# Start-up load order, split input load, earlier first shift products, and regrouped window-attention mask products

A Trainium2 kernel in raw Bass, reviewed for correctness before it was run.

## The reference

~~~python
import math
import jax
import jax.numpy as jnp
from jax import lax
import numpy as np
D_MODEL = 1024
BATCH = 1
SEQ = 256
DEPTH = 2
GRID_W = 64
CTX_LEN = 256
QBLK = 128
EPS = 1e-6
NEG_INF = -1e30
ROPE_DIM = 64
ROPE_BASE = 10000.0
N_MOD = 9
FFN_DIM = 2816
FFN_RES = 0.5
N_BRANCH = 3
DIFF_D = 64
DIFF_HEADS = D_MODEL // (2 * DIFF_D)
DIFF_V = 2 * DIFF_D
WIN_HEAD_DIM = 64
WIN_Q_HEADS = D_MODEL // WIN_HEAD_DIM
WIN_KV_HEADS = WIN_Q_HEADS // 4
WIN_GROUP = WIN_Q_HEADS // WIN_KV_HEADS
WINDOW = 128
WIN_SCALE = WIN_HEAD_DIM ** -0.5
MLA_HEADS = D_MODEL // 128
MLA_Q_RANK = 384
MLA_KV_RANK = 256
MLA_NOPE = 128
MLA_ROPE = ROPE_DIM
MLA_V = 128
MLA_SCALE = (MLA_NOPE + MLA_ROPE) ** -0.5
MIX_SPLITS = (
    DIFF_HEADS * 2 * DIFF_D,
    DIFF_HEADS * 2 * DIFF_D,
    DIFF_HEADS * DIFF_V,
    WIN_Q_HEADS * WIN_HEAD_DIM,
    WIN_KV_HEADS * WIN_HEAD_DIM,
    WIN_KV_HEADS * WIN_HEAD_DIM,
    MLA_Q_RANK,
    MLA_KV_RANK,
    MLA_ROPE,
    N_BRANCH * D_MODEL,
)
MIX_IN = sum(MIX_SPLITS)
MIX_CUTS = tuple(int(v) for v in np.cumsum(MIX_SPLITS)[:-1])
kernel_name = 'hybrid_diffusion_parallel_branch_block'
def rms_norm(x, g):
    xf = x.astype(jnp.float32)
    y = xf * lax.rsqrt(jnp.mean(xf * xf, axis=-1, keepdims=True) + EPS)
    return (y * g.astype(jnp.float32)).astype(x.dtype)
def modulate(x, shift, scale):
    return x * (1 + scale) + shift
def swiglu(x, w_in, w_out):
    a, b = jnp.split(x @ w_in, 2, axis=-1)
    return (jax.nn.silu(a) * b) @ w_out
def ffn_sublayer(t, shift, scale, gate, g_pre, g_post, w_in, w_out):
    y = swiglu(modulate(rms_norm(t, g_pre), shift, scale), w_in, w_out)
    return t + FFN_RES * gate * rms_norm(y, g_post)
def axial_rope_tables(n):
    rows = n // GRID_W
    row = jnp.repeat(jnp.arange(rows), GRID_W).astype(jnp.float32)
    col = jnp.tile(jnp.arange(GRID_W), rows).astype(jnp.float32)
    quarter = ROPE_DIM // 4
    inv_freq = 1.0 / (ROPE_BASE ** (jnp.arange(quarter, dtype=jnp.float32) / quarter))
    ang_r = row[:, None] * inv_freq
    ang_c = col[:, None] * inv_freq
    return (jnp.cos(ang_r), jnp.sin(ang_r), jnp.cos(ang_c), jnp.sin(ang_c))
def apply_rope2d(x, tabs):
    cr, sr, cc, sc = (t.reshape((1, t.shape[0]) + (1,) * (x.ndim - 3) + (t.shape[1],)) for t in tabs)
    xf = x.astype(jnp.float32)
    r1, r2, c1, c2 = jnp.split(xf, 4, axis=-1)
    out = jnp.concatenate([r1 * cr - r2 * sr, r2 * cr + r1 * sr,
                           c1 * cc - c2 * sc, c2 * cc + c1 * sc], axis=-1)
    return out.astype(x.dtype)
def maybe_rope(t, tabs):
    return t if tabs is None else apply_rope2d(t, tabs)
def project(hm, w_in):
    return jnp.split(hm @ w_in, MIX_CUTS, axis=-1)
def mixer_kv(parts, kv_norm_g, w_ukv, tabs):
    B, N = parts[0].shape[:2]
    a_k = maybe_rope(parts[1].reshape(B, N, DIFF_HEADS, 2, DIFF_D), tabs)
    a_v = parts[2].reshape(B, N, DIFF_HEADS, DIFF_V)
    b_k = maybe_rope(parts[4].reshape(B, N, WIN_KV_HEADS, WIN_HEAD_DIM), tabs)
    b_v = parts[5].reshape(B, N, WIN_KV_HEADS, WIN_HEAD_DIM)
    kv = (rms_norm(parts[7], kv_norm_g) @ w_ukv).reshape(B, N, MLA_HEADS, MLA_NOPE + MLA_V)
    c_kr = maybe_rope(parts[8], tabs)
    return (a_k, a_v, b_k, b_v, kv[..., :MLA_NOPE], c_kr, kv[..., MLA_NOPE:])
def mixer_q(parts, q_norm_g, w_uq, tabs):
    B, N = parts[0].shape[:2]
    a_q = maybe_rope(parts[0].reshape(B, N, DIFF_HEADS, 2, DIFF_D), tabs)
    b_q = maybe_rope(parts[3].reshape(B, N, WIN_KV_HEADS, WIN_GROUP, WIN_HEAD_DIM), tabs)
    q = (rms_norm(parts[6], q_norm_g) @ w_uq).reshape(B, N, MLA_HEADS, MLA_NOPE + MLA_ROPE)
    return (a_q, b_q, q[..., :MLA_NOPE], maybe_rope(q[..., MLA_NOPE:], tabs))
def diff_attend(q, k, v, lam):
    s = jnp.einsum('bqhnd,bkhnd->bhnqk', q, k, preferred_element_type=jnp.float32) / math.sqrt(DIFF_D)
    p = jax.nn.softmax(s, axis=-1)
    a = p[:, :, 0] - lam * p[:, :, 1]
    return jnp.einsum('bhqk,bkhe->bqhe', a.astype(v.dtype), v)
def sink_attend(q, segments, sink):
    B, Q = q.shape[:2]
    scores = []
    for k, v, mask in segments:
        s = jnp.einsum('bqhgd,bkhd->bhgqk', q, k, preferred_element_type=jnp.float32) * WIN_SCALE
        scores.append(s if mask is None else jnp.where(mask, s, NEG_INF))
    sink_col = jnp.broadcast_to(sink.astype(jnp.float32).reshape(1, WIN_KV_HEADS, WIN_GROUP, 1, 1),
                                (B, WIN_KV_HEADS, WIN_GROUP, Q, 1))
    p = jax.nn.softmax(jnp.concatenate(scores + [sink_col], axis=-1), axis=-1)
    outs = []
    start = 0
    for k, v, _ in segments:
        n = k.shape[1]
        outs.append(jnp.einsum('bhgqk,bkhd->bqhgd', p[..., start:start + n].astype(v.dtype), v))
        start += n
    return sum(outs[1:], outs[0])
def mla_attend(q_nope, q_rope, k_nope, k_rope, v):
    s = (jnp.einsum('bqhd,bkhd->bhqk', q_nope, k_nope, preferred_element_type=jnp.float32)
         + jnp.einsum('bqhr,bkr->bhqk', q_rope, k_rope, preferred_element_type=jnp.float32)) * MLA_SCALE
    p = jax.nn.softmax(s, axis=-1)
    return jnp.einsum('bhqk,bkhd->bqhd', p.astype(v.dtype), v)
def sweep_query_blocks(attend, qs, extra=()):
    S = qs[0].shape[1]
    nblk = S // QBLK
    blocks = tuple(jnp.moveaxis(q.reshape((q.shape[0], nblk, QBLK) + q.shape[2:]), 1, 0) for q in qs)
    out = lax.map(lambda xs: attend(*xs), blocks + tuple(extra))
    out = jnp.moveaxis(out, 0, 1)
    return out.reshape((out.shape[0], S) + out.shape[3:])
def band_blocks(t):
    B, S = t.shape[:2]
    nblk = S // QBLK
    tp = jnp.pad(t, [(0, 0), (QBLK, QBLK)] + [(0, 0)] * (t.ndim - 2))
    tp = tp.reshape((B, nblk + 2, QBLK) + t.shape[2:])
    band = jnp.concatenate([tp[:, :-2], tp[:, 1:-1], tp[:, 2:]], axis=2)
    return jnp.moveaxis(band, 1, 0)
def mix_latent(q, kv_lat, kv_ctx, lam, sink, band_mask, key_valid):
    a_q, b_q, c_qn, c_qr = q
    a_k, a_v, b_k, b_v, c_kn, c_kr, c_v = kv_lat
    ca_k, ca_v, cb_k, cb_v, cc_kn, cc_kr, cc_v = kv_ctx
    cat = lambda u, w: jnp.concatenate([u, w], axis=1)
    ka, va = cat(a_k, ca_k), cat(a_v, ca_v)
    ya = sweep_query_blocks(lambda qb: diff_attend(qb, ka, va, lam), (a_q,))
    yb = sweep_query_blocks(
        lambda qb, kb, vb, kvd: sink_attend(qb, ((kb, vb, band_mask & kvd[None, :]), (cb_k, cb_v, None)), sink),
        (b_q,), (band_blocks(b_k), band_blocks(b_v), key_valid))
    kn, kr, vc = cat(c_kn, cc_kn), cat(c_kr, cc_kr), cat(c_v, cc_v)
    yc = sweep_query_blocks(lambda qn, qr: mla_attend(qn, qr, kn, kr, vc), (c_qn, c_qr))
    return ya, yb, yc
def mix_context(q, kv_ctx, lam, sink):
    a_q, b_q, c_qn, c_qr = q
    a_k, a_v, b_k, b_v, c_kn, c_kr, c_v = kv_ctx
    ya = diff_attend(a_q, a_k, a_v, lam)
    yb = sink_attend(b_q, ((b_k, b_v, None),), sink)
    yc = mla_attend(c_qn, c_qr, c_kn, c_kr, c_v)
    return ya, yb, yc
def merge_branches(ya, yb, yc, gates, subln_g, lambda_init, branch_w, w_out):
    B, N = ya.shape[:2]
    ya = (rms_norm(ya, subln_g) * (1.0 - lambda_init)).reshape(B, N, DIFF_HEADS * DIFF_V)
    yb = yb.reshape(B, N, WIN_Q_HEADS * WIN_HEAD_DIM)
    yc = yc.reshape(B, N, MLA_HEADS * MLA_V)
    ga, gb, gc = jnp.split(jax.nn.sigmoid(gates), N_BRANCH, axis=-1)
    merged = ga * (ya @ branch_w[0]) + gb * (yb @ branch_w[1]) + gc * (yc @ branch_w[2])
    return merged @ w_out
def setup_inputs(seed: int = 0) -> dict:
    key = jax.random.key(seed)
    ks = jax.random.split(key, 19)
    nrm = lambda k, shape, scale: scale * jax.random.normal(k, shape, jnp.float32)
    return {
        'x': nrm(ks[0], (BATCH, SEQ, D_MODEL), 1.0),
        'c': nrm(ks[1], (BATCH, D_MODEL), 1.0),
        'ctx': nrm(ks[2], (BATCH, CTX_LEN, D_MODEL), 1.0),
        'c_ctx': nrm(ks[3], (D_MODEL,), 1.0),
        'ada_w': nrm(ks[4], (DEPTH, D_MODEL, N_MOD * D_MODEL), 0.3 * D_MODEL ** -0.5),
        'ada_b': nrm(ks[5], (DEPTH, N_MOD * D_MODEL), 0.02),
        'norm_g': 1.0 + nrm(ks[6], (DEPTH, 6, D_MODEL), 0.02),
        'ffn_w_in': nrm(ks[7], (DEPTH, 2, D_MODEL, 2 * FFN_DIM), D_MODEL ** -0.5),
        'ffn_w_out': nrm(ks[8], (DEPTH, 2, FFN_DIM, D_MODEL), FFN_DIM ** -0.5),
        'mix_w_in': nrm(ks[9], (DEPTH, D_MODEL, MIX_IN), D_MODEL ** -0.5),
        'diff_lambda': nrm(ks[10], (DEPTH, 4, DIFF_D), 0.1),
        'diff_subln_g': 1.0 + nrm(ks[11], (DEPTH, DIFF_V), 0.02),
        'win_sink': nrm(ks[12], (DEPTH, WIN_Q_HEADS), 0.5),
        'mla_q_norm_g': 1.0 + nrm(ks[13], (DEPTH, MLA_Q_RANK), 0.02),
        'mla_kv_norm_g': 1.0 + nrm(ks[14], (DEPTH, MLA_KV_RANK), 0.02),
        'mla_w_uq': nrm(ks[15], (DEPTH, MLA_Q_RANK, MLA_HEADS * (MLA_NOPE + MLA_ROPE)), MLA_Q_RANK ** -0.5),
        'mla_w_ukv': nrm(ks[16], (DEPTH, MLA_KV_RANK, MLA_HEADS * (MLA_NOPE + MLA_V)), MLA_KV_RANK ** -0.5),
        'branch_w': nrm(ks[17], (DEPTH, N_BRANCH, D_MODEL, D_MODEL), D_MODEL ** -0.5),
        'mix_w_out': nrm(ks[18], (DEPTH, D_MODEL, D_MODEL), D_MODEL ** -0.5),
    }
def reference(x, c, ctx, c_ctx, ada_w, ada_b, norm_g, ffn_w_in, ffn_w_out, mix_w_in,
              diff_lambda, diff_subln_g, win_sink, mla_q_norm_g, mla_kv_norm_g,
              mla_w_uq, mla_w_ukv, branch_w, mix_w_out):
    B, S, _ = x.shape
    tabs = axial_rope_tables(S)
    nblk = S // QBLK
    qq = jnp.arange(QBLK)[:, None]
    kk = jnp.arange(3 * QBLK)[None, :]
    band_mask = jnp.abs(kk - QBLK - qq) <= WINDOW
    kpos = jnp.arange(nblk)[:, None] * QBLK - QBLK + kk
    key_valid = (kpos >= 0) & (kpos < S)
    silu_c = jax.nn.silu(c)[:, None, :]
    silu_cc = jax.nn.silu(c_ctx)
    h = ctx
    for l in range(DEPTH):
        last = l == DEPTH - 1
        lambda_init = 0.8 - 0.6 * math.exp(-0.3 * l)
        mx = jnp.split(silu_c @ ada_w[l] + ada_b[l], N_MOD, axis=-1)
        mc = jnp.split(silu_cc @ ada_w[l] + ada_b[l], N_MOD, axis=-1)
        g = norm_g[l]
        dl = diff_lambda[l].astype(jnp.float32)
        lam = jnp.exp(jnp.sum(dl[0] * dl[1])) - jnp.exp(jnp.sum(dl[2] * dl[3])) + lambda_init
        x = ffn_sublayer(x, mx[0], mx[1], mx[2], g[0], g[1], ffn_w_in[l, 0], ffn_w_out[l, 0])
        h = ffn_sublayer(h, mc[0], mc[1], mc[2], g[0], g[1], ffn_w_in[l, 0], ffn_w_out[l, 0])
        px = project(modulate(rms_norm(x, g[2]), mx[3], mx[4]), mix_w_in[l])
        pc = project(modulate(rms_norm(h, g[2]), mc[3], mc[4]), mix_w_in[l])
        kv_x = mixer_kv(px, mla_kv_norm_g[l], mla_w_ukv[l], tabs)
        kv_c = mixer_kv(pc, mla_kv_norm_g[l], mla_w_ukv[l], None)
        q_x = mixer_q(px, mla_q_norm_g[l], mla_w_uq[l], tabs)
        ya, yb, yc = mix_latent(q_x, kv_x, kv_c, lam, win_sink[l], band_mask, key_valid)
        y = merge_branches(ya, yb, yc, px[9], diff_subln_g[l], lambda_init, branch_w[l], mix_w_out[l])
        x = x + mx[5] * rms_norm(y, g[3])
        if not last:
            q_c = mixer_q(pc, mla_q_norm_g[l], mla_w_uq[l], None)
            ca, cb, cc = mix_context(q_c, kv_c, lam, win_sink[l])
            yh = merge_branches(ca, cb, cc, pc[9], diff_subln_g[l], lambda_init, branch_w[l], mix_w_out[l])
            h = h + mc[5] * rms_norm(yh, g[3])
            h = ffn_sublayer(h, mc[6], mc[7], mc[8], g[4], g[5], ffn_w_in[l, 1], ffn_w_out[l, 1])
        x = ffn_sublayer(x, mx[6], mx[7], mx[8], g[4], g[5], ffn_w_in[l, 1], ffn_w_out[l, 1])
    return x
_drawn_inputs = setup_inputs
def setup_inputs(seed=0):
    import zlib
    import numpy as np
    out = dict(_drawn_inputs(seed))
    spreads = {}
    factors = {'norm_g': 5.389,
     'diff_lambda': 5.383,
     'diff_subln_g': 8.0,
     'win_sink': 8.0,
     'mla_q_norm_g': 8.0,
     'mla_kv_norm_g': 8.0}
    for name, (base, spread) in spreads.items():
        noise = np.random.default_rng([zlib.crc32(name.encode()), seed]).standard_normal(out[name].shape)
        drawn = base * np.exp(spread * noise) if base else spread * noise
        out[name] = jnp.asarray(drawn.astype(out[name].dtype))
    for name, factor in factors.items():
        out[name] = (out[name] * factor).astype(out[name].dtype)
    return out
~~~

## The kernel before

This version passed the check below.

Parts that the change does not touch are left out, as marked.

~~~python
import itertools
from contextlib import ExitStack
import numpy as np
import concourse.bass as bass
from concourse import mybir
F32 = mybir.dt.float32
F32R = mybir.dt.float32r
ALU = mybir.AluOpType
ACT = mybir.ActivationFunctionType
AX_X = mybir.AxisListType.X
P = 128
D = 1024
KC = D // P
S = 256
T = 512
LAYERS = 2
FFN = 2816
FC = FFN // P
N_MOD = 9
GRID_W = 64
ROPE = 64
EPS = 1e-6
NEG = -1e30
WINDOW = 128
Q_RANK, KV_RANK = 384, 256
QC, KVC = Q_RANK // P, KV_RANK // P
HEAD_SCALE = 64 ** -0.5
MLA_SCALE = (128 + 64) ** -0.5
LN_EXP = "natural_log_exp_and_others"
SILU = "silu_and_others"
EXP_TANH = "exp_and_others"
RAW = 4
SPLIT = 2
BANKS = 2
SCORE, TURN, OUT = 2, 6, 7
TOKEN_BANKS = {("v_b", 0): [2, 3], ("v_a", 0): [4, 5, 2, 3], ("v_b", 1): [4, 5], ("v_a", 1): [2, 3, 4, 5],
               ("uv", 0): [2, 3, 4, 5, 6, 7, 4, 5]}
STAT = 6
SHIFT_BANKS = [2, 3, 4, 5]
HALF_STAT = 7
HEAD = 8
BATCHES = 2
GROUP = 1024
FIRST_ADA = 2
ADA_PAIR = 2
ADA_RING = 2
# ... lines 47 to 76 left out
class Phase:
    def __init__(self, kind, layer, src=None, tokens=None, first=0, iters=0, groups=0, tiles=0, adds=None,
                 sub=None, post=None, pre=None, vectors=(), per_tile=1, dst=None, cols=0, x=None,
                 kpg=0, mode=None, blocks=0, nq=0, r=0, inside=(), scale=1.0, side=(), after=None, span=None,
                 head=False, fresh=False, products=(), half=False):
        self.kind, self.layer, self.src, self.tokens, self.first = kind, layer, src, tokens, first
        self.iters, self.groups, self.tiles, self.adds = iters, groups, tiles, dict(adds or {})
# ... lines 84 to 86 left out
        self.scale, self.side, self.after = scale, side, after
        self.span = slice(*(span or (0, tokens)))
        self.head, self.fresh, self.products, self.halved = head, fresh, products, half
        self.peel_first = self.peel_last = False
def ticks_of(ph):
    return ph.tiles if ph.kind == "latnorm" else 2 * ph.groups * ph.iters
# ... lines 93 to 112 left out
def make_plan():
# ... lines 114 to 117 left out
    def norm(layer, post, pre, tokens):
        adds = {"stat": int(bool(post)), "inv": bool(post) + bool(pre)}
        if post:
            adds.update(gated=KC if pre else BATCHES, x=KC if pre else BATCHES)
        if pre:
            adds.update(xsq=KC, xsum=KC, scaled=KC, xhi=KC, xlo=KC)
        add("norm", layer, post=post, pre=pre, tokens=tokens, adds=adds)
    def half_norm(layer, post, pre, half):
        adds = {"stat": 2, "inv": 2, "gated": BATCHES, "x": BATCHES, "xsq": BATCHES, "xsum": 3, "scaled": KC,
                "xhi": KC, "xlo": KC}
        return add("norm", layer, post=post, pre=pre, tokens=S, span=(half * S, half * S + S), adds=adds, half=True)
    def last_products(layer, post, pre, **kw):
        add("y", layer, span=(0, S), fresh=not kw.get("first", 0), **kw)
# ... lines 131 to 139 left out
    for layer in range(LAYERS):
        last = layer == LAYERS - 1
        nq = S if last else T
        def ffn(sub, tokens, post, pre, head=None):
            made = vectors[(layer, sub)]
            first = 0
            if head:
                products = add("head", layer, src="ffn_in", sub=sub, tokens=S, iters=1, groups=HEAD, tiles=HEAD,
                               head=True)
                half_norm(layer, *head, 1).products = (products,)
                add("ffn_in", layer, sub=sub, tokens=T, span=(S, T), iters=HEAD // 4, groups=4, tiles=4, head=True,
                    adds={"ghi": HEAD // 2, "glo": HEAD // 2})
                first = HEAD
# ... lines 153 to 156 left out
            if tokens == S:
                add("y", layer, iters=KC // 4, adds={"sq": KC, "acc": KC}, fresh=True, **kw)
                norm(layer, post, pre, tokens)
                return
            kw.update(iters=1, adds={"sq": KC // 2, "acc": KC // 2})
            add("y", layer, fresh=True, **kw)
            last_products(layer, post, pre, first=KC // 2, **kw)
        ffn(0, T, (layer, 0), (layer, 1), ((layer - 1, 2), (layer, 0)) if layer else None)
# ... lines 165 to 205 left out
        if last:
            add("y", layer, fresh=True, **kw)
            norm(layer, (layer, 1), (layer, 2), nq)
            ffn(2, nq, (layer, 2), None)
# ... lines 210 to 252 left out
    products = [ph for ph in plan if ph.iters]
    products[0].peel_first = True
    next(ph for ph in products if ph.kind == "rope").peel_first = True
    products[-1].peel_last = True
    return plan, g
def build(nc, io, silu_rows, x_kept, out):
    plan, all_groups = make_plan()
    lambda_init = [0.8 - 0.6 * float(np.exp(-0.3 * l)) for l in range(LAYERS)]
    with ExitStack() as ctx:
        def sb(name, shape, dt=F32):
            return ctx.enter_context(nc.sbuf_tensor(name, shape, dt))
# ... lines 264 to 305 left out
        KB = 1024
# ... lines 307 to 348 left out
        yfac = at("yfac", [P, 2, 4], 110 * KB + 1984)
        ident_r = at("ident_r", [P, P], 110 * KB, F32R)
        mask_r = at("mask_r", [P, 2, P], 110 * KB + 512, F32R)
        ps = ctx.enter_context(nc.psum_tensor("ps", [P, 8, 512], F32))
        def sem(name):
            return ctx.enter_context(nc.semaphore(name))
        raw_loaded = [sem(f"raw_loaded{s}") for s in range(RAW)]
        shift_w_loaded = [sem(f"shift_w_loaded{s}") for s in range(KC // ADA_PAIR)]
        scale_w_loaded = [sem(f"scale_w_loaded{s}") for s in range(KC)]
        ada_loaded = [sem(f"ada_loaded{s}") for s in range(ADA_RING)]
        x_loaded = sem("x_loaded")
        c_loaded = sem("c_loaded")
        biases_loaded = sem("biases_loaded")
# ... lines 362 to 411 left out
        def residual(ph, c):
            return base(ph, "x") + (c * BATCHES // KC if ph.halved else c) + 1
        def batch(t, ph, b):
            return t[:, b * KC // BATCHES:(b + 1) * KC // BATCHES, ph.span]
        def streams(span):
            return range(span.start // S, span.stop // S)
        def sl(s):
            return slice(s * S, (s + 1) * S)
        def source(ph, i, j):
            w = io[ph.src or ph.kind][ph.layer]
            def pick(ap, index):
                if isinstance(index, int):
# ... lines 424 to 506 left out
        def last_unit(ph, b):
            return (b + 1) * ph.per_block - 1
        def keys(qt):
            return 0 if qt < S // P else S // P
        def turns(ph):
            return 1 if ph.mode == "a" else 2
        def first_key(ph, u):
            return keys(ph.units[u][1])
        def of_c(t, ph, b):
            pair, half = divmod(b, ph.nq // S)
            return t[:, 2 * pair:2 * pair + 2, half * S:(half + 1) * S]
        def turned(ph, u, n):
            if ph.mode == "a":
# ... lines 520 to 527 left out
        def act_attention(act, ph):
            units, nq, many, l = ph.units, ph.nq, turns(ph), ph.layer
            shift = nb if ph.mode == "b" else mx
            def exp(u):
# ... lines 532 to 536 left out
                for n in range(2):
                    last = act.activation(prob(u)[:, n, 0:nk], ps[:, SCORE + 2 * e + n, 0:nk], ACT.Exp,
                                          bias=shift[:, e, n:n + 1], accum_out=sm[:, r, n:n + 1])
                last.then_inc(done["exp"], 1)
# ... lines 541 to 600 left out
        def dve_attention(dve, ph, step):
            units, nq, l = ph.units, ph.nq, ph.layer
            rows = nq // P
            def biases(u):
                b = units[u][0]
                e, nk = u % 2, T - first_key(ph, u) * P
                dve.wait_ge(done["score"], base(ph, "score") + u + 1)
                largest = dve.tensor_reduce(mx[:, e, :], ps[:, SCORE + 2 * e:SCORE + 2 * e + 2, 0:nk], AX_X, ALU.max,
                                            negate=True)
                if ph.mode == "b":
                    step(largest)
# ... lines 612 to 672 left out
                    biases(s + 3)
                if ph.mode == "c":
                    for b in ended(ph, s - 3):
                        output_low(b)
                yield
        def pe_attention(pe, ph):
            units, many = ph.units, turns(ph)
            q, k, v = {"a": (qk_a[:, 0:8, :], qk_a[:, 8:16, :], v_a), "b": (q_b, k_b, v_b), "c": (qn, kn, v_c)}[ph.mode]
            pe.wait_ge(done["rope"], base(ph, "rope") - (ph.mode == "a"))
            pe.wait_ge(done["vk"], base(ph, "vk") - (6 if ph.mode == "c" else 0))
            if ph.mode == "c":
                for b in range(BANKS):
                    pe.wait_ge(bank_free[b], tiles_before(ph, b))
            wait(pe, done["exp"], base(ph, "exp"))
            if ph.mode == "b":
                pe.wait_ge(mask_rounded, ph.layer + 1)
            def scores(u):
                b, kc = units[u][0], first_key(ph, u)
                e, nk, ks = u % 2, T - kc * P, slice(kc * P, T)
                wait(pe, done["exp"], base(ph, "exp") + u - 1 if u >= 2 else 0)
                qt = units[u][1]
                cols = slice(qt * P, (qt + 1) * P)
                if ph.mode == "c":
                    for n in range(2):
                        pe.matmul(ps[:, SCORE + 2 * e + n, 0:nk], q[:, 2 * b + n, cols], k[:, 2 * b + n, ks],
                                  start=True, stop=False)
                for n in range(2):
                    o = ps[:, SCORE + 2 * e + n, 0:nk]
                    half = slice(64 * n, 64 * n + 64)
                    if ph.mode == "c":
                        last = pe.matmul(o, qr[half, b, cols], kr[half, ks], start=False, stop=True)
                    else:
                        kb = b if ph.mode == "a" else b // 4
                        masked = ph.mode == "b" and kc == 0
                        last = pe.matmul(o, q[half, b, cols], k[half, kb, ks], start=True, stop=not masked)
                        if masked:
                            other = (1 - qt) * P
                            last = pe.matmul(ps[:, SCORE + 2 * e + n, other:other + P], ident_r[:, :], mask_r[:, qt, :],
                                             start=False, stop=True)
                last.then_inc(done["score"], 1)
            def turn(u, n):
                nk = T - first_key(ph, u) * P
                pe.wait_ge(done["prob"], base(ph, "prob") + u + 1)
                wait(pe, done["pt"], base(ph, "pt") + many * u + n)
                if ph.mode == "a":
                    wait(pe, done["yback"], base(ph, "yback") + sum(last_unit(ph, b) + 5 < u for b in range(8)))
                for c in range(nk // P):
                    cs = slice(c * P, (c + 1) * P)
                    last = pe.transpose(ps[:, TURN, cs], prob(u)[:, n, cs], ident[:, :])
                last.then_inc(done["turned"], 1)
            def weighted(u):
                b, kc0 = units[u][0], first_key(ph, u)
                pe.wait_ge(done["pt"], base(ph, "pt") + many * (u + 1))
                if u % ph.per_block == 0:
                    wait(pe, done["yraw"], base(ph, "yraw") + u // ph.per_block)
                pieces = [(n, kc) for n in range(many) for kc in range(kc0, T // P)]
                if ph.mode == "b":
                    pieces = [(n, kc) for kc in range(kc0, T // P) for n in range(many)]
                for n, kc in pieces:
                        rows = slice(64 * n, 64 * n + 64) if ph.mode == "b" else slice(0, P)
                        first = {"a": b, "b": b // 4, "c": 2 * b + n}[ph.mode] * P + rows.start
                        vs = slice(first, first + rows.stop - rows.start)
                        qt = units[u][1]
                        to = n * S + qt % 2 * P if ph.mode == "c" else qt * P
                        p = turned(ph, u, n)[:, (kc - kc0) * P:(kc - kc0 + 1) * P]
                        a, w = (p, v[:, kc, vs]) if ph.mode == "a" else (v[:, kc, vs], p)
                        last = pe.matmul(ps[rows, OUT, to:to + P], a, w, start=kc == kc0, stop=kc == T // P - 1)
                last.then_inc(done["pv"], 1)
            def turn_output(b):
                pe.wait_ge(done["yscaled"], base(ph, "yscaled") + b + 1)
                pe.wait_ge(done["pt"], base(ph, "pt") + min(last_unit(ph, b) + 6, len(units)))
                wait(pe, done["yback"], base(ph, "yback") + b)
                for t in range(ph.nq // P):
                    cs = slice(t * P, (t + 1) * P)
                    last = pe.transpose(ps[:, TURN, cs], yraw[:, b % 2, cs], ident[:, :])
                last.then_inc(done["yturned"], 1)
# ... lines 749 to 757 left out
                if s + 3 < len(units):
                    scores(s + 3)
                if many == 2 and s < len(units):
                    turn(s, 1)
                if 1 <= s <= len(units):
                    weighted(s - 1)
                if ph.mode == "a":
                    for b in ended(ph, s - 5):
                        turn_output(b)
                yield
        def pool_attention(pool, ph):
            nq = ph.nq
            yield
            for s in range(ph.steps):
                for b in ended(ph, s - 4):
                    pool.wait_ge(done["yfactor"], base(ph, "yfactor") + b + 1)
                    rows = nq // P
                    part = yraw[:, b % 2, 0:nq].rearrange("p (t c) -> p t c", t=rows)
                    factors = yfac[:, b % 2, 0:rows].unsqueeze(2).to_broadcast([P, rows, P])
                    pool.tensor_tensor(part, part, factors, ALU.mult).then_inc(done["yscaled"], 1)
                yield
                for b in ended(ph, s - 6):
                    pool.wait_ge(done["yhi"], base(ph, "yhi") + b + 1)
                    pool.tensor_tensor(yalo[:, b, 0:nq], ya[:, b, 0:nq], yahi[:, b, 0:nq].bitcast(F32),
                                       ALU.subtract).then_inc(done["ylo"], 1)
                yield
        @block.sync
        def _(sp):
            sp.dma_start(cvec[:, :, :], io["cvec"]).then_inc(c_loaded, 16)
            sp.dma_start(c_all[:, :], io["c_rows"].to_broadcast([P, 2 * D])).then_inc(c_all_loaded, 16)
            def load_shift_w(pair):
                some = slice(pair * ADA_PAIR, (pair + 1) * ADA_PAIR)
                sp.dma_start(shift_w[:, some, :], io["shift_w"][pair]).then_inc(shift_w_loaded[pair], 16)
            def load_scale_w(block):
                sp.dma_start(scale_w[:, block, :], io["scale_w"][block]).then_inc(scale_w_loaded[block], 16)
            for block in range(KC // 2):
                load_scale_w(block)
            sp.dma_start(x[:, :, :], io["x"]).then_inc(x_loaded, 16)
            for block in range(KC // 2, KC):
                load_scale_w(block)
            sp.dma_start(ada_b[:, :, :, :, :], io["ada_b"]).then_inc(biases_loaded, 16)
            sp.dma_start(norm_g[:, :, :, :, :], io["norm_g"]).then_inc(biases_loaded, 16)
            for pair in range(KC // ADA_PAIR):
                load_shift_w(pair)
            sp.wait_ge(silu_rows_made, 2)
            sp.dma_start(silu_rows, c_all[0:1, :]).then_inc(silu_rows_stored, 16)
            def group_loads(ph, i):
                for j in range(ph.groups):
                    g = Idx(ph.g + j, ph.groups, i)
                    wait(sp, lo_ready, g.val(1 - RAW))
                    src, n = source(ph, i, j)
                    sp.dma_start(raw[:, g.ring(RAW), 0:n], src).then_inc(raw_loaded[g.ring(RAW)], 16)
            for ph in plan:
                if ph.iters and ph.head:
                    for i in range(ph.iters):
                        group_loads(ph, i)
                elif ph.iters:
                    run(sp, ph, lambda i, ph=ph: group_loads(ph, i))
            for b in range(BATCHES):
                some = slice(b * KC // BATCHES, (b + 1) * KC // BATCHES)
                sp.wait_ge(done["x"], base(plan[-1], "x") + b + 1)
                sp.dma_start(out[:, some, :], x[:, some, 0:S]).then_inc(stored, 16)
            sp.wait_ge(stored, 16 * BATCHES)
        @block.gpsimd
        def _(pool):
            def add_square(n, number, cols):
                pool.wait_ge(done["sq"], n.val(1))
                wait(pool, done["acc"], n.val())
                pool.tensor_tensor(acc[:, cols], acc[:, cols], tmp[:, number, cols], ALU.add)\
                    .then_inc(done["acc"], 1)
            def squares_added(ph):
                for tile in range(ph.iters * ph.tiles):
                    add_square(Idx(base(ph, "sq") + tile, 0, 0), tile % 2, ph.span)
            def spill(ph):
                pool.wait_ge(done["x"], residual(ph, KC - 1))
                many = S if ph.layer == LAYERS - 1 else T
                pool.dma_start(x_kept[:, :, 0:many], x[:, :, 0:many]).then_inc(x_stored, 16)
            def load_ada(block):
                index = block.val()
                src = io["ada_rows"][index] if isinstance(index, int) else \
                    io["ada_rows"][bass.ds(index, 1)].rearrange("o p n -> (o p) n")
                slot = block.ring(ADA_RING)
                pool.dma_start(ada[:, slot, :], src).then_inc(ada_loaded[slot], 16)
# ... lines 841 to 878 left out
            for dst, name in small:
                pool.dma_start(dst[tuple([slice(None)] * len(dst.shape))], io[name]).then_inc(consts_loaded, 16)
            pool.dma_start(sink[:, :, :].rearrange("p l n -> p (l n)"),
                           io["sink"].to_broadcast([P, LAYERS * 16])).then_inc(consts_loaded, 16)
            for j in range(ADA_RING):
                load_ada(Idx(j, 0, 0))
# ... lines 885 to 928 left out
        def _(act):
# ... lines 930 to 959 left out
            def act_tile(ph, i, j):
# ... lines 961 to 972 left out
                if ph.kind == "rope":
# ... lines 974 to 976 left out
                    if tk == T:
                        last = act.activation(rope_dst(ph, i, j, slice(S, T)), out[:, S:T], ACT.Copy, scale=ph.scale)
                    last.then_inc(free, 1)
                elif ph.dst == "lat":
                    c = ph.first + j
                    if c == 0:
                        act.wait_ge(done["made"], base(ph, "made"))
                        act.activation(ident_r[:, :], ident[:, :], ACT.Copy)
                        act.activation(mask_r[:, :, :], mask[:, :, :], ACT.Copy).then_inc(mask_rounded, 1)
                    act.activation(lsq[:, c, 0:tk], out, ACT.Square).then_inc(done["lsq"], 1)
                    act.activation(lat[:, c, 0:tk], out, ACT.Copy).then_inc(free, 1)
# ... lines 988 to 1082 left out
                yield
                yield
                square(ph, 0)
                yield
                square(ph, 1)
                yield
                inverse(HALF_STAT, ph.span, D, base(ph, "stat") + 2)
                yield
                yield
                for c in range(0, KC, 2):
                    normed_high(ph, c)
                    normed_high(ph, c + 1)
                    yield
            use_table(SILU)
            act.wait_ge(c_loaded, 16)
            act.activation(cvec[:, :, :], cvec[:, :, :], ACT.Silu).then_inc(silu_c, 1)
            act.wait_ge(c_all_loaded, 16)
            for s in range(2):
                row = c_all[:, s * D:(s + 1) * D]
                act.activation(row, row, ACT.Silu).then_inc(silu_rows_made, 1)
            use_table(LN_EXP)
            act.wait_ge(consts_made, 2)
            for ph in plan:
                tk = ph.tokens
                if ph.kind == "norm" and ph.halved:
                    beside(act_norm(ph), itertools.chain(*[act_products(part) for part in ph.products]))
                elif ph.overlapped:
                    pass
                elif ph.kind == "norm":
                    if ph.post:
                        inverse(STAT, ph.span, D, base(ph, "stat") + 1)
                    if ph.pre:
                        for c in range(KC):
                            if ph.post:
                                act.wait_ge(done["x"], residual(ph, c))
                            elif c == 0:
                                act.wait_ge(x_loaded, 16)
                            if c < 2:
                                wait(act, done["acc"], base(ph, "acc"))
                            else:
                                act.wait_ge(done["xsum"], base(ph, "xsum") + c - 1)
                            act.activation(tmp[:, c % 2, 0:tk], x[:, c, 0:tk], ACT.Square)\
                               .then_inc(done["xsq"], 1)
                        inverse(STAT, ph.span, D, base(ph, "xsum") + KC, "xsum")
                        if not ph.post:
                            split_hi(Idx(0, 0, 0))
                        for c in range(KC):
                            if not ph.post:
                                act.wait_ge(shifts_made, c // ADA_PAIR + 1)
                            normed_high(ph, c)
                elif ph.kind == "ffn_in":
                    use_table(SILU)
                    def body(i, ph=ph, tk=tk):
                        for j in range(2):
                            g = Idx(ph.g + 2 * j, ph.groups, i)
                            split_hi(g.plus(1))
                            split_hi(g.plus(2))
                            a, b = bank(ph, i, 2 * j), bank(ph, i, 2 * j + 1)
                            act.wait_ge(group_used, last_group(ph, i, 2 * j).val(1))
                            act.activation(tmp[:, 0, 0:tk], ps[:, a.ring(BANKS), 0:tk], ACT.Silu)\
                               .then_inc(bank_free[a.ring(BANKS)], 1)
                            act.wait_ge(bank_free[b.ring(BANKS)], b.lap(BANKS, 1))
                            act.activation(chunk(ghi, Idx(ph.first // 2 + j, 2, i), tk), tmp[:, 1, 0:tk], ACT.Copy)\
                               .then_inc(done["ghi"], 1)
                    if ph.head:
                        for i in range(ph.iters):
                            body(i)
                    else:
                        run(act, ph, body)
                elif ph.kind == "y":
                    use_table(LN_EXP)
                    if ph is lambda_beside:
# ... lines 1155 to 1197 left out
        def _(dve):
# ... lines 1199 to 1215 left out
            def dve_tile(ph, i, j):
# ... lines 1217 to 1225 left out
                if ph.kind == "rope":
# ... lines 1227 to 1232 left out
                    dve.wait_ge(rope_mul, r.val(1))
                    dve.tensor_tensor(rope_dst(ph, i, j, slice(0, S)),
                                      acc[:, r.ring(2) * S:(r.ring(2) + 1) * S], b, ALU.add)\
                       .then_inc(done["rope"], 1)
# ... lines 1237 to 1313 left out
            def first_scales():
# ... lines 1315 to 1323 left out
                step(scale_or_gate(dve, 0, 1))
            def shift_biased(pair):
                some = slice(pair * ADA_PAIR, (pair + 1) * ADA_PAIR)
                dve.wait_ge(first_shift, pair + 1)
                src = ps[:, SHIFT_BANKS[pair], 0:2 * ADA_PAIR].rearrange("p (c n) -> p c n", n=2)
                dve.tensor_tensor(mods[:, 0, 0, some, :], src, ada_b[:, 0, 0, some, :], ALU.add)\
                   .then_inc(shifts_made, 1)
            def small_constants():
# ... lines 1332 to 1366 left out
            def residual_added(ph, b):
                many = [P, KC // BATCHES, S]
                dve.tensor_tensor(batch(work, ph, b), batch(work, ph, b),
                                  inv[:, ph.span].unsqueeze(1).to_broadcast(many), ALU.mult).then_inc(done["gated"], 1)
# ... lines 1371 to 1427 left out
            def finish_vectors(ph):
                first = ada_order.index(ph.vectors[0]) * KC
                last = first + len(ph.vectors) * KC
                dve.wait_ge(ada_dot, 2 * last)
                span = slice(2 * (FIRST_ADA * KC + first), 2 * (FIRST_ADA * KC + last))
                step(dve.tensor_tensor(mods_flat[:, span], mods_flat[:, span], ada_b_flat[:, span], ALU.add))
                for l, m in ph.vectors:
# ... lines 1435 to 1439 left out
            for ph in plan:
# ... lines 1441 to 1445 left out
                elif ph.kind == "norm":
                    if ph.post:
                        newton(step, dve, base(ph, "inv") + 1, STAT, ph.span, D)
                        residual_ready(ph)
                        if not ph.pre:
                            for b in range(BATCHES):
                                residual_added(ph, b)
                            continue
# ... lines 1454 to 1458 left out
                    if ph.pre:
# ... lines 1460 to 1467 left out
                        for c in range(KC):
                            if c + 2 < KC:
                                scaled(ph, c + 2)
                                if not ph.post and c % ADA_PAIR == 0:
                                    shift_biased(c // ADA_PAIR + 1)
                            if not ph.post:
                                dve.wait_ge(shifts_made, c // ADA_PAIR + 1)
                            normed_low(ph, c)
                    if not ph.post:
# ... lines 1477 to 1559 left out
        def _(pe):
            def shift_products(blocks):
                pe.wait_ge(silu_c, 1)
                for block in blocks:
                    if block % ADA_PAIR == 0:
                        pe.wait_ge(shift_w_loaded[block // ADA_PAIR], 16)
                    for c in range(KC):
                        pair, n = divmod(block, ADA_PAIR)
                        last = pe.matmul(ps[:, SHIFT_BANKS[pair], 2 * n:2 * n + 2],
                                         shift_w[:, block, c * P:(c + 1) * P], cvec[:, c, :],
                                         start=c == 0, stop=c == KC - 1)
                last.then_inc(first_shift, 1)
            def stat(ph, before):
                wait(pe, done["refined"], base(ph, "inv") + before)
                wait(pe, done["pt"], base(ph, "pt"))
                pe.matmul(ps[:, STAT, 0:ph.tokens], ones[:, :], acc[:, 0:ph.tokens], start=True, stop=True)\
                  .then_inc(done["stat"], 1)
            def group_pieces(ph, j):
# ... lines 1578 to 1597 left out
            def group_products(ph, i, j):
# ... lines 1599 to 1601 left out
                for tile, c, col, start, stop in pieces:
# ... lines 1603 to 1615 left out
                    w = whi[:, s, col:col + P]
                    pe.matmul(o, w, hi[:, first + c, ph.span], start=start, stop=False)
                    pe.matmul(o, w, lo[:, first + c, ph.span], start=False, stop=False)
                yield
                pe.wait_ge(lo_ready, g.val(1))
                for tile, c, col, start, stop in pieces:
                    hi, lo, first, _, _ = moving(ph, tile)
                    n = bank(ph, i, tile)
                    last = pe.matmul(ps[:, n.ring(BANKS), ph.span], wlo[:, s, col:col + P], hi[:, first + c, ph.span],
                                     start=False, stop=stop)
                    if stop and len({piece[0] for piece in pieces}) == 2 and tile == pieces[0][0]:
                        last.then_inc(first_done, 1)
# ... lines 1628 to 1648 left out
            def token_products(ph, i, j):
# ... lines 1650 to 1654 left out
                for low in range(2):
# ... lines 1656 to 1658 left out
                    for t in blocks:
# ... lines 1660 to 1662 left out
                        for c in range(ph.kpg):
                            kc = first + j * ph.kpg + c
                            if ph.x == "x" and i == 0 and t == blocks[0] and not low:
                                pe.wait_ge(done["xlo"], base(ph, "xlo") - KC + kc + 1)
                            cols = slice(c * ph.cols, (c + 1) * ph.cols)
                            tokens = slice(t * P, (t + 1) * P)
                            if low:
                                last = pe.matmul(o, hi[:, kc, tokens], wlo[:, s, cols], start=False,
                                                 stop=j == ph.groups - 1 and c == ph.kpg - 1)
                            else:
                                pe.matmul(o, hi[:, kc, tokens], whi[:, s, cols], start=j == 0 and c == 0,
                                          stop=False)
                                pe.matmul(o, lo[:, kc, tokens], whi[:, s, cols], start=False, stop=False)
                last.then_inc(group_used, 1)
                yield
            def pe_products(ph):
                for i in range(ph.iters):
                    for j in range(ph.groups):
                        yield from (token_products if ph.kind == "v" else group_products)(ph, i, j)
            def pe_norm(ph):
                def total(parts):
                    for part in parts:
                        last = pe.matmul(ps[:, HALF_STAT, ph.span], ones[:, :], part, start=part is parts[0],
                                         stop=part is parts[-1])
                    last.then_inc(done["stat"], 1)
                pe.wait_ge(done["acc"], base(ph, "acc"))
                pe.wait_ge(done["refined"], base(ph, "inv"))
                wait(pe, done["yraw"], base(ph, "yraw"))
                wait(pe, bank_free[HALF_STAT], ph.heads)
                total([acc[:, ph.span]])
                for slot in range(9):
                    yield
                pe.wait_ge(done["xsum"], base(ph, "xsum") + 3)
                pe.wait_ge(done["refined"], base(ph, "inv") + 1)
                total([squares[:, c, :] for c in range(2)])
                for slot in range(4):
                    yield
                pe.wait_ge(done["refined"], base(ph, "inv") + 2)
                yield
            for ph in plan:
                if ph.kind == "norm" and ph.halved:
                    beside(pe_norm(ph), itertools.chain(*[pe_products(part) for part in ph.products]))
                elif ph.overlapped:
                    pass
                elif ph.kind == "norm":
                    if ph.post:
                        pe.wait_ge(done["acc"], base(ph, "acc"))
                        stat(ph, 0)
                    if ph.pre:
                        wait(pe, done["refined"], base(ph, "inv") + (1 if ph.post else 0))
                        for c in range(KC):
                            pe.wait_ge(done["xsq"], base(ph, "xsq") + c + 1)
                            pe.matmul(ps[:, STAT, 0:ph.tokens], ones[:, :], tmp[:, c % 2, 0:ph.tokens],
                                      start=c == 0, stop=c == KC - 1).then_inc(done["xsum"], 1)
                    if not ph.post:
                        for first in range(0, KC, ADA_PAIR):
                            shift_products(range(first, first + ADA_PAIR))
                elif ph.kind == "attn":
                    interleave(ph, pe_attention(pe, ph), pe_tiles(ph))
                elif ph.kind == "v":
                    wait(pe, done["exp"], base(ph, "exp"))
                    wait(pe, done["pt"], base(ph, "pt"))
                    wait(pe, done["yback"], base(ph, "yback"))
                    wait(pe, done["yraw"], base(ph, "yraw"))
                    for i in range(ph.iters):
                        for j in range(ph.groups):
                            for half in token_products(ph, i, j):
                                pass
                elif ph.iters and not ph.overlapped:
                    if ph is lambda_beside:
                        pe.wait_ge(consts_made, 2 + 2 * LAYERS)
                        pe.wait_ge(done["refined"], 1)
                        pe.matmul(ps[:, STAT, 0:2 * LAYERS], ones[0:64, :],
                                  dprod[:, :, :].rearrange("p l n -> p (l n)"), start=True, stop=True)\
                          .then_inc(lam_sum, 1)
                    def body(i, ph=ph):
                        for j in range(ph.groups):
                            for half in group_products(ph, i, j):
                                pass
                    if ph.head:
                        for i in range(ph.iters):
                            body(i)
                    else:
                        run(pe, ph, body)
def blocked(w):
    *lead, k, m = w.shape
    n = len(lead)
    w = w.reshape(*lead, k // P, P, m // P, P)
    w = w.transpose(*range(n), n + 2, n + 1, n, n + 3)
    return w.reshape(*lead, m // P, P, k)
def by_rows(w, cols, kpg):
# ... lines 1754 to 1756 left out
def layout(x, c, ctx, c_ctx, ada_w, ada_b, norm_g, ffn_w_in, ffn_w_out, mix_w_in, diff_lambda, diff_subln_g,
           win_sink, mla_q_norm_g, mla_kv_norm_g, mla_w_uq, mla_w_ukv, branch_w, mix_w_out):
    L = LAYERS
# ... lines 1760 to 1762 left out
    a["c_rows"] = np.concatenate([c[0], c_ctx])[None, :]
    a["shift_w"] = blocked(ada_w[0][:, :D]).reshape(-1, ADA_PAIR, P, D).transpose(0, 2, 1, 3)
    a["scale_w"] = ada_w[0][:, D:2 * D].T.reshape(-1, P, D)
    a["ada_rows"] = ada_w.transpose(0, 2, 1).reshape(-1, P, D)[FIRST_ADA * KC:]
# ... lines 1767 to 1811 left out
def kernel(**inputs):
    import concourse.bacc as bacc
    from concourse.bass_utils import run_bass_kernel_spmd
    arrays = layout(**{name: np.asarray(t) for name, t in inputs.items()})
    nc = bacc.Bacc("TRN2", target_bir_lowering=False, num_devices=1)
    io = {name: nc.dram_tensor(f"in_{name}", t.shape, F32, kind="ExternalInput").ap()
          for name, t in arrays.items()}
    out = nc.dram_tensor("out", (P, KC, S), F32, kind="ExternalOutput").ap()
    silu_rows = nc.dram_tensor("silu_rows", (1, 2 * D), F32).ap()
    x_kept = nc.dram_tensor("x_kept", (P, KC, T), F32).ap()
    build(nc, io, silu_rows, x_kept, out)
    r = run_bass_kernel_spmd(nc, [{f"in_{name}": t for name, t in arrays.items()}], core_ids=[0])
    y = r.results[0]["out"]
    return y.transpose(2, 1, 0).reshape(1, S, D)
~~~

## The change

The change shortens the start of the kernel and tidies one stretch of attention. The input `x` arrives in two halves so that ScalarE can square the first four chunks while the rest is still loading, and the first pair of shift weights is loaded early so that TensorE can do that pair's products before the statistics. The remaining shift weights move behind the store of the silu rows. In window attention the two score products of a unit are issued back to back, with both mask products after them.

~~~diff
--- before.py
+++ after.py
@@ -704,12 +704,13 @@
                     else:
                         kb = b if ph.mode == "a" else b // 4
                         masked = ph.mode == "b" and kc == 0
                         last = pe.matmul(o, q[half, b, cols], k[half, kb, ks], start=True, stop=not masked)
-                        if masked:
-                            other = (1 - qt) * P
-                            last = pe.matmul(ps[:, SCORE + 2 * e + n, other:other + P], ident_r[:, :], mask_r[:, qt, :],
-                                             start=False, stop=True)
+                if ph.mode == "b" and kc == 0:
+                    other = (1 - qt) * P
+                    for n in range(2):
+                        last = pe.matmul(ps[:, SCORE + 2 * e + n, other:other + P], ident_r[:, :], mask_r[:, qt, :],
+                                         start=False, stop=True)
                 last.then_inc(done["score"], 1)
             def turn(u, n):
                 nk = T - first_key(ph, u) * P
                 pe.wait_ge(done["prob"], base(ph, "prob") + u + 1)
@@ -789,19 +790,27 @@
                 some = slice(pair * ADA_PAIR, (pair + 1) * ADA_PAIR)
                 sp.dma_start(shift_w[:, some, :], io["shift_w"][pair]).then_inc(shift_w_loaded[pair], 16)
             def load_scale_w(block):
                 sp.dma_start(scale_w[:, block, :], io["scale_w"][block]).then_inc(scale_w_loaded[block], 16)
-            for block in range(KC // 2):
-                load_scale_w(block)
-            sp.dma_start(x[:, :, :], io["x"]).then_inc(x_loaded, 16)
-            for block in range(KC // 2, KC):
+            def load_x(b):
+                some = slice(b * KC // BATCHES, (b + 1) * KC // BATCHES)
+                sp.dma_start(x[:, some, :], io["x"][:, some, :]).then_inc(x_loaded, 16)
+            load_scale_w(0)
+            load_scale_w(1)
+            load_shift_w(0)
+            load_scale_w(2)
+            load_scale_w(3)
+            load_x(0)
+            load_scale_w(4)
+            load_x(1)
+            for block in range(5, KC):
                 load_scale_w(block)
             sp.dma_start(ada_b[:, :, :, :, :], io["ada_b"]).then_inc(biases_loaded, 16)
             sp.dma_start(norm_g[:, :, :, :, :], io["norm_g"]).then_inc(biases_loaded, 16)
-            for pair in range(KC // ADA_PAIR):
-                load_shift_w(pair)
             sp.wait_ge(silu_rows_made, 2)
             sp.dma_start(silu_rows, c_all[0:1, :]).then_inc(silu_rows_stored, 16)
+            for pair in range(1, KC // ADA_PAIR):
+                load_shift_w(pair)
             def group_loads(ph, i):
                 for j in range(ph.groups):
                     g = Idx(ph.g + j, ph.groups, i)
                     wait(sp, lo_ready, g.val(1 - RAW))
@@ -1114,10 +1123,10 @@
                     if ph.pre:
                         for c in range(KC):
                             if ph.post:
                                 act.wait_ge(done["x"], residual(ph, c))
-                            elif c == 0:
-                                act.wait_ge(x_loaded, 16)
+                            elif c * BATCHES % KC == 0:
+                                act.wait_ge(x_loaded, 16 * (c * BATCHES // KC + 1))
                             if c < 2:
                                 wait(act, done["acc"], base(ph, "acc"))
                             else:
                                 act.wait_ge(done["xsum"], base(ph, "xsum") + c - 1)
@@ -1707,16 +1716,18 @@
                 elif ph.kind == "norm":
                     if ph.post:
                         pe.wait_ge(done["acc"], base(ph, "acc"))
                         stat(ph, 0)
+                    else:
+                        shift_products(range(ADA_PAIR))
                     if ph.pre:
                         wait(pe, done["refined"], base(ph, "inv") + (1 if ph.post else 0))
                         for c in range(KC):
                             pe.wait_ge(done["xsq"], base(ph, "xsq") + c + 1)
                             pe.matmul(ps[:, STAT, 0:ph.tokens], ones[:, :], tmp[:, c % 2, 0:ph.tokens],
                                       start=c == 0, stop=c == KC - 1).then_inc(done["xsum"], 1)
                     if not ph.post:
-                        for first in range(0, KC, ADA_PAIR):
+                        for first in range(ADA_PAIR, KC, ADA_PAIR):
                             shift_products(range(first, first + ADA_PAIR))
                 elif ph.kind == "attn":
                     interleave(ph, pe_attention(pe, ph), pe_tiles(ph))
                 elif ph.kind == "v":
~~~

## The check

The check is the build for the chip, then a run in the instruction-level simulator with its race detector on. The run must end, and the outputs must be finite and agree with the reference within bounds. The ways it can end:

A. it passes
B. a data race: two accesses to the same memory (SBUF, PSUM or DRAM) that nothing orders, a PSUM bank conflict among them
C. a semaphore race: a wait that different increments can meet, or an increment or clear that is not ordered with a wait and can change what the wait sees
D. deadlock or hang: instructions wait on each other for ever, whether the build finds the cycle, the simulator stops, or the run times out
E. NaN or inf turns up in an output or on the way
F. wrong values: finite, but they differ from the reference by more than the check allows
G. a read of memory that was never written or still holds another tile's data, or an access out of bounds
H. the build refuses the kernel: no space, an operand or instruction that the hardware rules do not allow, or a check of the builder such as low-precision accumulation
I. the chip stops the program with an error

## The review, before the run

**Input load in halves (least trusted).** `load_x(b)` issues `sp.dma_start(x[:, some, :], io["x"][:, some, :]).then_inc(x_loaded, 16)` for b = 0 and 1. The slices are chunks 0:4 and 4:8, so together they cover `x`.

Both DMAs increment the same semaphore. Between them in the sync stream stands only `load_scale_w(4)`, with no wait, so both can be in flight together.

The reader is ScalarE's first norm: `elif c * BATCHES % KC == 0: act.wait_ge(x_loaded, 16 * (c * BATCHES // KC + 1))`. With KC = 8 and BATCHES = 2 this waits for 16 at c = 0 and for 32 at c = 4.

The wait for 32 is sound, because it is the total of both DMAs. The wait for 16 is not tied to `load_x(0)`. The Trainium skill's DMA page says that the 16 counts come from engines finishing independently, that completion is not FIFO per issuing engine, and that two in-flight DMAs on one semaphore can satisfy the first threshold early.

For example, 10 increments from the first half and 6 from the second reach 16 while part of `x[:, 0:4, :]` is still missing. All 16 could even come from the second half. `act.activation(tmp[:, c % 2, 0:tk], x[:, c, 0:tk], ACT.Square)` would then read `x` while it is being written.

The old code had one DMA and one wait for 16, so the question did not arise. Nearby loads that are awaited one at a time have a semaphore per slot: `raw_loaded[g.ring(RAW)]`, `scale_w_loaded[block]`, `shift_w_loaded[pair]`, `ada_loaded[slot]`. A visible shared one, `stored`, is awaited only at its total, `16 * BATCHES`. `x_loaded` is now shared and awaited at a partial value. A detector should object at that wait, or at the unordered read behind it.

**Shift weights and products.** Pair 0 is loaded without any wait, as before, only earlier. Pairs 1 to 3 follow `sp.wait_ge(silu_rows_made, 2)`. ScalarE makes those increments after waiting for `c_loaded` and `c_all_loaded` alone, before any norm work, so no cycle forms.

TensorE runs `shift_products(range(ADA_PAIR))`, then the statistics, then pairs 1 to 3. Every pair is done once, and `first_shift` still counts 1 to 4 in pair order, matching `dve.wait_ge(first_shift, pair + 1)`. The new `else` runs only when `ph.post` is empty, the same condition as the later loop.

The early products write bank 2 (`SHIFT_BANKS[0]`) and the statistics write bank 6, so their zero regions are separate. TensorE's new early waits are `silu_c` and `shift_w_loaded[0]`, and neither needs the statistics. The last shift product keeps its old place, so later reuse of that space is ordered as before.

**Mask products.** For mode b with `kc == 0`, each score product has `start=True, stop=False` into bank `SCORE + 2 * e + n`. The mask product adds to the same bank with `start=False, stop=True`. The two open groups lie in different banks, so the second start cannot clear the first group's bits.

`other` depends only on `qt`, so hoisting it keeps the columns. `last` is the second mask product, and TensorE completes matmuls in order, so `done["score"]` still covers all four and counts one per unit. Mode c and unmasked units are unchanged.

**Other readers and numerics.** The visible tail of the norm on VectorE follows the inverse, which needs all eight squares, hence the wait for 32. Dtypes and the order of additions into each score element are unchanged. No new uninitialised read appears apart from the early read of `x`. In a simulator run without the check the values could come out right, so a pass depends on the detector treating DMAs of one queue as ordered.

Chances: A 12, B 11, C 71, D 1, E 1, F 1, G 2, H 1, I 0.

Forecast: C

## The result

The version failed with a semaphore race.

~~~text
SemaphoreRace: Activation (I-2317) waits for semaphore $118 x_loaded >= 16, which can be met by SP (I-104) (incremented it to 16) and also by SP (I-106) (incremented it to 32): on hardware the wait may pass after either.
~~~

## The repair

A later version passed the same check. Against the failing version:

~~~diff
--- before.py
+++ after.py
@@ -350,19 +350,19 @@
         ident_r = at("ident_r", [P, P], 110 * KB, F32R)
         mask_r = at("mask_r", [P, 2, P], 110 * KB + 512, F32R)
         ps = ctx.enter_context(nc.psum_tensor("ps", [P, 8, 512], F32))
         def sem(name):
             return ctx.enter_context(nc.semaphore(name))
         raw_loaded = [sem(f"raw_loaded{s}") for s in range(RAW)]
         shift_w_loaded = [sem(f"shift_w_loaded{s}") for s in range(KC // ADA_PAIR)]
         scale_w_loaded = [sem(f"scale_w_loaded{s}") for s in range(KC)]
         ada_loaded = [sem(f"ada_loaded{s}") for s in range(ADA_RING)]
-        x_loaded = sem("x_loaded")
+        x_loaded = [sem(f"x_loaded{b}") for b in range(BATCHES)]
         c_loaded = sem("c_loaded")
         biases_loaded = sem("biases_loaded")
         consts_loaded = sem("consts_loaded")
         consts_made = sem("consts_made")
         silu_c = sem("silu_c")
         silu_rows_made = sem("silu_rows_made")
         silu_rows_stored = sem("silu_rows_stored")
         c_all_loaded = sem("c_all_loaded")
         c_spread = sem("c_spread")
@@ -787,19 +787,19 @@
             sp.dma_start(cvec[:, :, :], io["cvec"]).then_inc(c_loaded, 16)
             sp.dma_start(c_all[:, :], io["c_rows"].to_broadcast([P, 2 * D])).then_inc(c_all_loaded, 16)
             def load_shift_w(pair):
                 some = slice(pair * ADA_PAIR, (pair + 1) * ADA_PAIR)
                 sp.dma_start(shift_w[:, some, :], io["shift_w"][pair]).then_inc(shift_w_loaded[pair], 16)
             def load_scale_w(block):
                 sp.dma_start(scale_w[:, block, :], io["scale_w"][block]).then_inc(scale_w_loaded[block], 16)
             def load_x(b):
                 some = slice(b * KC // BATCHES, (b + 1) * KC // BATCHES)
-                sp.dma_start(x[:, some, :], io["x"][:, some, :]).then_inc(x_loaded, 16)
+                sp.dma_start(x[:, some, :], io["x"][:, some, :]).then_inc(x_loaded[b], 16)
             load_scale_w(0)
             load_scale_w(1)
             load_shift_w(0)
             load_scale_w(2)
             load_scale_w(3)
             load_x(0)
             load_scale_w(4)
             load_x(1)
             for block in range(5, KC):
@@ -1119,19 +1119,19 @@
                     pass
                 elif ph.kind == "norm":
                     if ph.post:
                         inverse(STAT, ph.span, D, base(ph, "stat") + 1)
                     if ph.pre:
                         for c in range(KC):
                             if ph.post:
                                 act.wait_ge(done["x"], residual(ph, c))
                             elif c * BATCHES % KC == 0:
-                                act.wait_ge(x_loaded, 16 * (c * BATCHES // KC + 1))
+                                act.wait_ge(x_loaded[c * BATCHES // KC], 16)
                             if c < 2:
                                 wait(act, done["acc"], base(ph, "acc"))
                             else:
                                 act.wait_ge(done["xsum"], base(ph, "xsum") + c - 1)
                             act.activation(tmp[:, c % 2, 0:tk], x[:, c, 0:tk], ACT.Square)\
                                .then_inc(done["xsq"], 1)
                         inverse(STAT, ph.span, D, base(ph, "xsum") + KC, "xsum")
                         if not ph.post:
                             split_hi(Idx(0, 0, 0))
~~~

## Why

**Lines that cause it.** The change splits the load of `x` into two DMAs on one semaphore: `sp.dma_start(x[:, some, :], io["x"][:, some, :]).then_inc(x_loaded, 16)`, called as `load_x(0)` and `load_x(1)`. In the sync stream only `load_scale_w(4)` stands between the two calls. It is itself a DMA start and waits for nothing, so the second half can be issued while the first is in flight.

ScalarE waits with `act.wait_ge(x_loaded, 16 * (c * BATCHES // KC + 1))` under `elif c * BATCHES % KC == 0`. With `KC = 8` and `BATCHES = 2` the condition holds at c = 0 and c = 4. The thresholds are 16 * (0 + 1) = 16 and 16 * (1 + 1) = 32.

**How the message comes about.** In issue order the first load takes `x_loaded` from 0 to 16 and the second takes it from 16 to 32. The message names exactly these two: "incremented it to 16" and "incremented it to 32".

The wait it names is `x_loaded >= 16`, which is the one at c = 0. Nothing orders the second load's increments after that wait, so either load can contribute to the count of 16.

The wait at c = 4 asks for 32, which is all that both loads give, so it can only mean that both are complete. The message does not mention it.

**What an early pass would mean.** Suppose ten of the first load's sixteen increments have arrived, along with six of the second's. The count is 16 and the wait passes, yet six engines still owe data for chunks 0 to 3. ScalarE then runs `act.activation(tmp[:, c % 2, 0:tk], x[:, c, 0:tk], ACT.Square)` on a partly filled `x`.

The version before had one DMA for all of `x` and one wait for 16, its full total, so a pass had only one meaning.

**What the repair does.** Three lines belong together:

- `x_loaded = [sem(f"x_loaded{b}") for b in range(BATCHES)]` makes one semaphore per half.
- `.then_inc(x_loaded[b], 16)` gives each load its own.
- `act.wait_ge(x_loaded[c * BATCHES // KC], 16)` waits for the full count of the half about to be read: index 0 at c = 0 and index 1 at c = 4.

Each semaphore now has one DMA and a total of 16, so 16 can only mean that this half has landed. This cures the fault and does not merely silence the check: the early read is no longer possible, and the overlap of squaring with the second half is kept.

A smaller variant would keep the single semaphore and wait for 32 at c = 0. It would be correct on the same reasoning but would give up that overlap (not run).

**What has nothing to do with it.** The repair leaves alone the order of the loads, the early `load_shift_w(0)`, the pairs moved behind `sp.wait_ge(silu_rows_made, 2)`, the early `shift_products(range(ADA_PAIR))` and the regrouped mask products. The version with all of them passed.

**What is not settled.** No run shows whether the values would have come out wrong in the simulator without the detector. No run on a chip is shown.

## On a chip

Yes, it could do harm on a chip: ScalarE could square stale parts of `x` and the first norm's statistics would be silently wrong, depending on timing. This rests on the Trainium skill's page on DMA, which says that two DMAs in flight on one semaphore can satisfy the first threshold before the first has landed, and reports stale reads on trn2 from that pattern in another program; this kernel was not run on a chip.

## The review in hindsight

The review was right in both cause and letter. The deciding step was to ask, for each threshold, which increments can reach it: "The wait for 32 is sound, because it is the total of both DMAs. The wait for 16 is not tied to `load_x(0)`." Comparing `x_loaded` with the neighbouring loads that have a semaphore per slot supported it and pointed to the form the repair took.

One sentence goes too far: "All 16 could even come from the second half." By the DMA page each engine's increment is a strongly ordered write that lands after every earlier write of that engine. Both halves span 128 partitions, so each should use all 16 engines, if the DRAM side is laid out with the same outer dimension. An engine's second increment then follows its own first one, and sixteen increments from the second half would already mean a count of 32. The mixed example of 10 and 6 does not have this problem, and it is enough for the race.

The clearances of the shift products, the load order and the mask products agree with the repaired version, which keeps them all and passed.

## What to carry to other kernels

When one DMA is split into several, recheck every wait on its semaphore: if the DMAs can be in flight together, a threshold below the total of all that may have been issued on it by then does not say which of them has landed. Give each piece that is awaited on its own while another may be in flight a semaphore of its own, or wait for the whole total. Issue order on one queue does not make a partial count safe, because the engines serving a DMA finish independently.
